# A change to a kernel

A Trainium2 kernel in Tile for eight cores. Each change is traced through the code before it is run; then its result is given, and at the end why.

## The inputs

From the reference program:

~~~python
D_MODEL = 2048
BATCH = 1
SEQ = 256
DEPTH = 2
CTX_LEN = 256
GRID_W = 64
Q_BLOCK = 128
ROPE_THETA = 10000.0
EPS = 1e-6
GQA_HEADS = 8
GQA_KV_HEADS = 2
GQA_GROUP = GQA_HEADS // GQA_KV_HEADS
GQA_HEAD_DIM = 128
GQA_WIDTH = GQA_HEADS * GQA_HEAD_DIM
MLA_HEADS = 8
MLA_NOPE_DIM = 128
MLA_ROPE_DIM = 64
MLA_QK_DIM = MLA_NOPE_DIM + MLA_ROPE_DIM
MLA_V_DIM = 128
MLA_Q_RANK = 512
MLA_KV_RANK = 512
MLA_WIDTH = MLA_HEADS * MLA_V_DIM
D_MIX = GQA_WIDTH + MLA_WIDTH
IN_SIZES = (GQA_WIDTH, GQA_KV_HEADS * GQA_HEAD_DIM, GQA_KV_HEADS * GQA_HEAD_DIM, GQA_WIDTH,
            MLA_Q_RANK, MLA_KV_RANK, MLA_ROPE_DIM, MLA_WIDTH)
D_IN = GQA_WIDTH + 2 * GQA_KV_HEADS * GQA_HEAD_DIM + GQA_WIDTH + MLA_Q_RANK + MLA_KV_RANK + MLA_ROPE_DIM + MLA_WIDTH
kernel_name = "hybrid_gqa_mla_prefix_dit"
_drawn_inputs = setup_float32
def setup_float32(seed: int = 0) -> dict:
    key = jax.random.key(0)
    ks = jax.random.split(key, 16)
    f = jnp.float32
    nrm = lambda k, shape, s: jax.random.normal(k, shape, f) * s
    return {
        "x": nrm(ks[0], (BATCH, SEQ, D_MODEL), 1.0),
        "c": nrm(ks[1], (BATCH, D_MODEL), 1.0),
        "ctx": nrm(ks[2], (BATCH, CTX_LEN, D_MODEL), 1.0),
        "c_ctx": nrm(ks[3], (D_MODEL,), 1.0),
        "w_ada": nrm(ks[4], (DEPTH, D_MODEL, 3 * D_MODEL), 0.5 * D_MODEL ** -0.5),
        "b_ada": nrm(ks[5], (DEPTH, 3 * D_MODEL), 0.01),
        "norm_g": 1.0 + nrm(ks[6], (DEPTH, D_MODEL), 0.02),
        "w_in": nrm(ks[7], (DEPTH, D_MODEL, D_IN), D_MODEL ** -0.5),
        "q_gain": 1.0 + nrm(ks[8], (DEPTH, GQA_HEAD_DIM), 0.02),
        "k_gain": 1.0 + nrm(ks[9], (DEPTH, GQA_HEAD_DIM), 0.02),
        "cq_gain": 1.0 + nrm(ks[10], (DEPTH, MLA_Q_RANK), 0.02),
        "ckv_gain": 1.0 + nrm(ks[11], (DEPTH, MLA_KV_RANK), 0.02),
        "w_uq": nrm(ks[12], (DEPTH, MLA_Q_RANK, MLA_HEADS * MLA_QK_DIM), MLA_Q_RANK ** -0.5),
        "w_ukv": nrm(ks[13], (DEPTH, MLA_KV_RANK, MLA_HEADS * (MLA_NOPE_DIM + MLA_V_DIM)), MLA_KV_RANK ** -0.5),
        "w_out": nrm(ks[14], (DEPTH, D_MIX, D_MODEL), D_MIX ** -0.5),
        "final_g": 1.0 + nrm(ks[15], (D_MODEL,), 0.02),
    }
def setup_float32(seed=0):
    import zlib
    import numpy as np
    out = dict(_drawn_inputs(seed))
    spreads = {}
    factors = {'ctx': 3.851,
     'b_ada': 8.0,
     'norm_g': 8.0,
     'q_gain': 8.0,
     'k_gain': 8.0,
     'cq_gain': 8.0,
     'ckv_gain': 8.0,
     'w_uq': 3.664,
     'final_g': 2.746}
    for name, (base, spread) in spreads.items():
        noise = np.random.default_rng([zlib.crc32(name.encode()), seed]).standard_normal(out[name].shape)
        drawn = base * np.exp(spread * noise) if base else spread * noise
        out[name] = __import__('jax').numpy.asarray(drawn.astype(out[name].dtype))
    for name, factor in factors.items():
        out[name] = (out[name] * factor).astype(out[name].dtype)
    return out
def setup_inputs():
    return {k: jnp.asarray(v).astype(jnp.bfloat16) for k, v in setup_float32(0).items()}
~~~

## The kernel

This version passes the check below. Parts that the changes do not touch are left out, as marked.

~~~python
from contextlib import ExitStack
import numpy as np
import concourse.bass as bass
from concourse import mybir
F32 = mybir.dt.float32
F32R = mybir.dt.float32r
F16 = mybir.dt.float16
BF16 = mybir.dt.bfloat16
AF = mybir.ActivationFunctionType
ALU = mybir.AluOpType
AX = mybir.AxisListType
D = 2048
EPS = 1e-6
KT = D // 128
GRID_W = 64
OFF_Q, OFF_KV, OFF_G, OFF_C, OFF_KR, OFF_M = 0, 1024, 1536, 2560, 3584, 3648
def input_shard_spec():
    return {}
def _rope_tables(rot_dim, n=256):
    rows = n // GRID_W
    row = np.repeat(np.arange(rows, dtype=np.float64), GRID_W)
    col = np.tile(np.arange(GRID_W, dtype=np.float64), rows)
    nf = rot_dim // 4
    inv = 10000.0 ** (-np.arange(nf, dtype=np.float64) / nf)
    ang = np.concatenate([row[:, None] * inv[None], col[:, None] * inv[None]], axis=-1)
    cos, sin = np.cos(ang).T, np.sin(ang).T
    return (
        np.concatenate([cos, cos], 0).astype(np.float32),
        np.concatenate([-sin, sin], 0).astype(np.float32),
    )
def _swap(n):
    m = np.zeros((n, n), np.float32)
    h = n // 2
    for i in range(n):
        m[i, (i + h) % n] = 1.0
    return m
def kernel(tc, ins, outs):
    nc = tc.nc
    out = outs[0]
    V, S, PE, G = nc.vector, nc.scalar, nc.tensor, nc.gpsimd
    pid = nc.partition_id()
    half = pid // 4
    with ExitStack() as es:
# ... lines 44 to 50 left out
        pat = es.enter_context(tc.psum_pool(name="pat", bufs=2))
        pbs = es.enter_context(tc.psum_pool(name="pbs", bufs=1))
        def mmp(shape, name="mm"):
            return pmm.tile(shape, F32, name=name, tag="mm")
        def ssp(shape, name="ss"):
            return pss.tile(shape, F32, name=name, tag="ss")
        def atp(shape, name="at"):
            return pat.tile(shape, F32, name=name, tag="at")
        ada_all = [big.tile([128, 8, 8], F32, name=f"ada_all{l}") for l in range(2)]
        c_all = big.tile([128, 8, 2, 512], F16, name="c_all")
        cs_all = big.tile([8, 512], F32R, name="cs_all")
        kv_all = big.tile([128, 8, 2, 320], F16, name="kv_all")
        y_all = [[big.tile([128, 8, 256], F16, name=f"y_all{j}{hd}") for hd in range(2)] for j in range(2)]
        h_full = big.tile([128, 2, 16, 256], F16, name="h_full")
        x_all = [h_full[:, j, :, :].rearrange("p (r b) f -> p r (b f)", b=2) for j in range(2)]
        xs_all = [big.tile([8, 256], F32R, name=f"xs_all{j}") for j in range(2)]
        f_all = [y_all[0][t][:] for t in range(2)]
        fs_all = [big.tile([128, 8, 1], F32, name=f"fs_all{t}") for t in range(2)]
# ... lines 69 to 73 left out
        def send(pairs):
            sem = next(sems)
            tot = 0
            for dst, src, pat_ in pairs:
                tot += cc.remote_dma_broadcast_einops(dst, src, remote_sem=sem, repeat=pat_)
            cc.wait_inc(sem, tot, acquire=[d for d, _, _ in pairs])
        ET = mybir.EngineType
        ms = tc.manual_schedule(engines={ET.PE, ET.Activation, ET.DVE})
        ms.__enter__()
        c_sb = const.tile([128, 2, 16], BF16, name="c_sb")
        S.dma_start(out=c_sb[:, 0, :], in_=ins["c_ctx"][:].rearrange("(p k) -> p k", k=16))
        S.dma_start(out=c_sb[:, 1, :], in_=ins["c"][0, :].rearrange("(p k) -> p k", k=16))
# ... lines 86 to 96 left out
        def compact(tab):
            t3 = tab.reshape(tab.shape[0], GRID_W and 4, GRID_W)
            h = tab.shape[0] // 2
            nf = h // 2
            r, c = np.ones((tab.shape[0], 4), np.float32), np.ones((tab.shape[0], GRID_W), np.float32)
            for o in (0, h):
                r[o:o + nf] = t3[o:o + nf, :, 0]
                c[o + nf:o + h] = t3[o + nf:o + h, 0, :]
            return np.concatenate([r, c], 1)
        def packed(parts, name, eng):
# ... lines 107 to 112 left out
            t = const.tile(list(arr.shape), F32, name=name)
# ... lines 114 to 119 left out
        row1 = const.tile([20, 128], BF16, name="row1")
        row2 = const.tile([9, 256], BF16, name="row2")
        x_t = [big.tile([128, D], BF16, name=f"x_t{t}", tag=f"x_t{t}") for t in range(4)]
        def load_x(t):
            src = ins["ctx"][0, t * 128:(t + 1) * 128, :] if t < 2 else ins["x"][0, (t - 2) * 128:(t - 1) * 128, :]
            nc.sync.dma_start(out=x_t[t][:], in_=src)
        load_x(0)
        identf, flag_, sel_, *ctabs = packed([np.eye(128), flags, selc] + [compact(t_) for t_ in (c128, s128, c64, s64)], "pack0", S)
        S.dma_start(out=row2[0:6, :], in_=ins["b_ada"][:, :].rearrange("l (s c) -> (l s) c", s=3)[:, bass.ds(pid * 256, 256)])
        S.dma_start(out=row2[6:8, :], in_=ins["norm_g"][:, bass.ds(pid * 256, 256)])
        S.dma_start(out=row2[8:9, :], in_=ins["final_g"][bass.ds(pid * 256, 256)].rearrange("(o d) -> o d", o=1))
        G.dma_start(out=row1[0:2, :], in_=ins["q_gain"][:, :])
        G.dma_start(out=row1[2:4, :], in_=ins["k_gain"][:, :])
        G.dma_start(out=row1[4:12, :], in_=ins["cq_gain"][:, :].rearrange("l (k d) -> (l k) d", d=128))
        G.dma_start(out=row1[12:20, :], in_=ins["ckv_gain"][:, :].rearrange("l (k d) -> (l k) d", d=128))
        S.preload_act_table_set("natural_log_exp_and_others")
        gates = {"src": None}
        def gate(t):
            if gates["src"] is not None:
                G.tensor_copy(t[0:1, 0, 0:1], gates["src"])
            return t
        def load_ada(l, which, ws):
            wa = ins["w_ada"][l, :, :].rearrange("(p k) (s c) -> p k s c", k=16, s=3)
            for s in which:
                if s == 2:
                    ws[s] = []
                    for hh in range(2):
                        t = gate(big.tile([128, 8, 256], BF16, name=f"wgate{l}{hh}", tag=f"x_t{2 + hh}"))
                        nc.sync.dma_start(out=t[:], in_=wa[:, hh * 8:(hh + 1) * 8, s, bass.ds(pid * 256, 256)])
                        ws[s].append(t)
                    continue
                t = gate(wpool.tile([128, 16, 256], BF16, name=f"wada{s}_{l}", tag=f"wada{s}"))
                nc.sync.dma_start(out=t[:], in_=wa[:, :, s, bass.ds(pid * 256, 256)])
                ws[s] = t
            return ws
        def load_win(l, names, d):
            wr = ins["w_in"][l, :, :].rearrange("(k p) n -> p k n", p=128)
            shapes = {
                "c": (OFF_C + pid * 128, 128),
                "kv": (OFF_KV + (pid % 4) * 128, 128),
                "kr": (OFF_KR, 64),
                "q": (OFF_Q + pid * 128, 128),
                "g": (OFF_G + pid * 128, 128),
                "m": (OFF_M + pid * 128, 128),
            }
            for nm in names:
                off, n = shapes[nm]
                t = gate(wpool.tile([128, 16, n], BF16, name=f"w{nm}{l}", tag=f"w{nm}"))
                nc.sync.dma_start(out=t[:], in_=wr[:, :, bass.ds(off, n)] if nm != "kr" else wr[:, :, off:off + n])
                d[nm] = t
            return d
        def load_mla(l):
            a = gate(wpool.tile([128, 4, 192], BF16, name=f"wuq{l}", tag="wuq"))
            nc.sync.dma_start(out=a[:], in_=ins["w_uq"][l, :, :].rearrange("(k p) n -> p k n", p=128)[:, :, bass.ds(pid * 192, 192)])
            b = gate(wpool.tile([128, 4, 256], BF16, name=f"wukv{l}", tag="wukv"))
            nc.sync.dma_start(out=b[:], in_=ins["w_ukv"][l, :, :].rearrange("(k p) n -> p k n", p=128)[:, :, bass.ds(pid * 256, 256)])
            return a, b
        def load_wout(l):
            ts = []
            for hd in range(2):
                t = gate(big.tile([128, 8, 256], BF16, name=f"wout{l}{hd}", tag=f"x_t{hd}"))
                nc.sync.dma_start(out=t[:], in_=ins["w_out"][l, hd * 1024:(hd + 1) * 1024, :].rearrange("(k p) n -> p k n", p=128)[:, :, bass.ds(pid * 256, 256)])
                ts.append(t)
            return ts
        wada0 = load_ada(0, (1,), {})
        load_ada(0, (0,), wada0)
        ident = const.tile([128, 128], BF16, name="ident")
        V.tensor_copy(ident[:], identf)
        ident16 = const.tile([128, 128], F16, name="ident16")
        V.tensor_copy(ident16[:], identf)
        onesb = const.tile([128, 128], BF16, name="onesb")
        V.memset(onesb[:], 1.0)
        onesf = const.tile([128, 128], F32, name="onesf")
        V.memset(onesf[:], 1.0)
        onesr = const.tile([128, 128], F32R, name="onesr")
        V.tensor_copy(onesr[:], onesf[:])
        onesD = const.tile([8, 128], F32R, name="onesD")
        V.tensor_scalar(onesD[:], onesf[0:8, :], 1.0 / D, None, op0=ALU.mult)
        sel = const.tile([8, 2, 128], F32R, name="selr")
        G.tensor_copy(sel[:], sel_[0:8, :].rearrange("p (s o) -> p s o", o=1).to_broadcast([8, 2, 128]))
        swap = const.tile([128, 128], F32, name="swap")
        swap64t = const.tile([64, 64], F32, name="swap64")
# ... lines 202 to 206 left out
        for i_, n_ in enumerate((128, 128, 64, 64)):
            t = const.tile([n_, 256], F32, name=f"tab{i_}")
# ... lines 209 to 214 left out
        epst = const.tile([128, 1], F32, name="epst")
# ... lines 216 to 219 left out
        sil = const.tile([128, 3, 32], F32, name="sil")
# ... lines 221 to 225 left out
        sce = const.tile([128, 16, 2, 2], F16, name="sce")
# ... lines 227 to 229 left out
        col2 = const.tile([128, 2, 9], F32, name="col2")
        def col2_mm():
            colp = atp([128, 64], "colp")
            for b in range(2):
                PE.matmul(colp[:, b * 9:(b + 1) * 9], row2[:, b * 128:(b + 1) * 128], ident[0:9, 0:9], start=True, stop=True)
            V.tensor_copy(col2[:], colp[:, 0:18].rearrange("p (b n) -> p b n", b=2))
            V.tensor_scalar(col2[:, :, 1:6:3], col2[:, :, 1:6:3], 1.0, None, op0=ALU.add)
        sce_t = {"t": sce}
        gbc = const.tile([128, 2, 256], F32, name="gbc")
        def bcast(i, col):
            gbp = atp([128, 256], "gbp")
            for b in range(2):
                dgg = wk.tile([128, 128], F32R, name="dgg", tag="f1kr", bufs=2)
                V.tensor_scalar(dgg[:], identf, col(b), None, op0=ALU.mult)
                PE.matmul(gbp[:, b * 128:(b + 1) * 128], onesr[:], dgg[:], start=True, stop=True)
            V.tensor_copy(gbc[:, i, :], gbp[:])
        def ada_part(s, ws):
            return ada_part2(ada_part1(s, ws, atp([128, 2, 4], "adap")))
        def ada_part1(s, ws, ps):
            for b in range(2):
                for k in range(16):
                    w_ = ws[s][:, k, :] if s < 2 else ws[s][k // 8][:, k % 8, :]
                    PE.matmul(ps[:, b, :], w_[:, b * 128:(b + 1) * 128], sce_t["t"][:, k, :, :].rearrange("p h j -> p (h j)"), start=(k == 0), stop=(k == 15))
            return ps
        def ada_part2(ps):
            sb = sm.tile([128, 2, 4], F32, name="adas", tag="adas")
            V.tensor_copy(sb[:], ps[:])
            return sb
        s_own = [None, None]
        def ada_sc(l, ws, pss_=None):
            msg = msg0 if l == 0 else const.tile([128, 2, 2, 2], F32, name=f"ada_msg{l}")
            for s, o in ((0, 1), (1, 0)):
                p = ada_part(s, ws) if pss_ is None else pss_[s]
                for b in range(2):
                    V.scalar_tensor_tensor(msg[:, b, o, :], p[:, b, 0:2], col2[:, b, l * 3 + s:l * 3 + s + 1], p[:, b, 2:4], op0=ALU.add, op1=ALU.add)
                    if s == 1:
                        V.tensor_scalar(msg[:, b, o, :], msg[:, b, o, :], col2[:, b, 6 + l:7 + l], None, op0=ALU.mult)
            s_own[l] = msg
            send([(ada_all[l][:], msg[:].rearrange("p b s j -> p (b s j)"), "R p f -> S p R f")])
        def ada_gate(l, ps):
            t = const.tile([128, 2, 2], F32, name=f"gate{l}")
            p = ada_part2(ps)
            for b in range(2):
                V.scalar_tensor_tensor(t[:, b, :], p[:, b, 0:2], col2[:, b, l * 3 + 2:l * 3 + 3], p[:, b, 2:4], op0=ALU.add, op1=ALU.add)
            return t
        msg0 = const.tile([128, 2, 2, 2], F32, name="ada_msg0")
        s_own[0] = msg0
        gates["src"] = None
        xo = big.tile([128, 4, 256], BF16, name="xo")
        def aview(l):
            return ada_all[l][:].rearrange("p r (b s j) -> p (r b) s j", b=2, s=2)
        def shift_cols(l, late=None):
            t = const.tile([128, 16, 2, 2], F16, name=f"shf{l}")
            if late is not None:
                S.copy(t[0:1, 0, 0, 0:1], late)
            a = aview(l)[:, :, 1, :]
            S.copy(t[:, :, 0, :], a)
            V.tensor_tensor(t[:, :, 1, :], a, t[:, :, 0, :], op=ALU.subtract)
            return t
        def rstd_into(r, ps, scale=1.0, pw=-0.5):
            S.activation(r, ps, AF.Ln, scale=scale, bias=epst[:])
            S.activation(r, r, AF.Exp, scale=pw)
        rbc = big.tile([128, 2, 256], F32, name="rbc")
        rflat = rbc[:].rearrange("p j f -> p (j f)")
        xlo = big.tile([128, 2, 16, 256], BF16, name="xlo", tag="xlo")
        h16 = xlo[:].bitcast(F16)
        def xt(t, eng):
            j, tt = t // 2, t % 2
            for k4 in range(4):
                ps = (mmp if k4 % 2 else ssp)([128, 4, 128], "xtp")
                for kk in range(4):
                    k = k4 * 4 + kk
                    PE.matmul(ps[:, kk, :], x_t[t][:, k * 128:(k + 1) * 128], ident[:], start=True, stop=True)
                dst = xlo[:, j, k4 * 4:k4 * 4 + 4, tt * 128:(tt + 1) * 128]
                (S.copy if eng[k4] == "S" else V.tensor_copy)(dst, ps[:])
        ssq = const.tile([128, 4], F32, name="ssq")
        ssqs = [ssq[:, t:t + 1] for t in range(4)]
        def rows_stat(t):
            junk = y_all[t // 2][t % 2][:].rearrange("p k f -> p (k f)")
            S.activation(junk, x_t[t][:], AF.Square, accum_out=ssqs[t])
# ... lines 310 to 313 left out
        ada_sc(0, wada0)
        gates["src"] = s_own[0][0:1, 1, 0, 1:2]
        wada1 = {}
        win0 = load_win(0, ("c", "q", "kv", "kr"), {})
        krtab = np.zeros((64, 8, 2, 64), np.float32)
        krtab[:, 0:4, 0] = 1.0
# ... lines 320 to 322 left out
        krt = const.tile([64, 2, 64], F32, name="krt")
        nc.sync.dma_start(out=krt[:], in_=nc.inline_tensor(krtab, name="krtab_d")[:, bass.ds(pid, 1), :, :].squeeze(1))
        load_win(0, ("g",), win0)
        gates["src"] = None
        load_ada(1, (1, 0), wada1)
        a0 = aview(0)
        asp = const.tile([128, 4, 16, 2], F32, name="asp")
# ... lines 330 to 333 left out
        def hk(E, k):
            for s_, dst in ((2, lambda k: h_full[:, :, k, :]), (3, hlo)):
                for j in range(2):
                    o, i, c_ = dst(k)[:, j, :], xlo[:, j, k, :], asp[:, s_, k, j:j + 1]
                    if E is S:
                        S.activation(o, i, AF.Copy, scale=c_)
                    else:
                        E.tensor_scalar(o, i, c_, None, op0=ALU.mult)
        hls = {}
        def hlo(k):
            i = k // 4
            if i not in hls:
                hls[i] = big.tile([128, 2, 4, 256], F16, name=f"hl{i}", tag=f"x_t{i}")
            return hls[i][:, :, k % 4, :]
        def h16k(E, k):
            for j in range(2):
                o, i, c_ = h16[:, j, k, :], xlo[:, j, k, :], a0[:, k, 0, j:j + 1]
                if E is S:
                    S.activation(o, i, AF.Copy, scale=c_)
                else:
                    E.tensor_scalar(o, i, c_, None, op0=ALU.mult)
        def rstd_dg(ts):
            for t in ts:
                dg = wk.tile([128, 128], F32, name="dg", tag="f1k", bufs=4)
                V.tensor_scalar(dg[:], identf, ssqs[t], None, op0=ALU.mult)
                dgs[t] = dg
        def rstd_mm(ts):
            if "rp" not in hold:
                hold["rp"] = atp([128, 512], "rxp")
            for t in ts:
                PE.matmul(hold["rp"][:, t * 128:(t + 1) * 128], onesf[:], dgs[t][:], start=True, stop=True)
        dgs = {}
        hold = {}
        flag = const.tile([128, 3], F32, name="flag")
        G.tensor_copy(flag[:], flag_.rearrange("p (r f) -> p r f", f=3)[:, bass.ds(pid, 1), :].squeeze(1))
        kg = const.tile([128, 2], F32, name="kg")
        cose = const.tile([128, 256], F32, name="cose")
        G.tensor_scalar(cose[:], cos128, 1.0, flag[:, 2:3], op0=ALU.subtract, op1=ALU.mult)
        col1 = const.tile([128, 24], F32, name="col1")
        def col1_mm():
            colq = atp([128, 24], "colq")
            PE.matmul(colq[:, 0:20], row1[:], ident[0:20, 0:20], start=True, stop=True)
            V.tensor_copy(col1[:, 0:20], colq[:, 0:20])
            PE.matmul(colq[:, 20:24], swap128, col1[:, 0:4], start=True, stop=True)
            V.tensor_copy(col1[:, 20:24], colq[:, 20:24])
            V.tensor_scalar(kg[:], col1[:, 2:4], 1.0, flag[:, 1:2], op0=ALU.subtract, op1=ALU.mult)
            V.tensor_scalar(kg[:], kg[:], 1.0, None, op0=ALU.add)
        def make_tabs(l):
            qt = const.tile([128, 2, 256], F32, name=f"qtab{l}", tag="qtab")
            kt = const.tile([128, 2, 256], F32, name=f"ktab{l}", tag="ktab")
            cg = const.tile([128, 1], F32, name=f"cgain{l}")
            V.tensor_copy(cg[:], col1[:, bass.ds(pid + half * 4 + (4 + 4 * l), 1)])
            E = G if l == 0 else V
            E.tensor_scalar(kt[:, 0, :], cose[:], 1.0, kg[:, l:l + 1], op0=ALU.add, op1=ALU.mult)
            E.tensor_scalar(kt[:, 1, :], sin128, flag[:, 2:3], col1[:, 22 + l:23 + l], op0=ALU.mult, op1=ALU.mult)
            E.tensor_scalar(qt[:, 0, :], cos128, col1[:, l:l + 1], None, op0=ALU.mult)
            E.tensor_scalar(qt[:, 1, :], sin128, col1[:, 20 + l:21 + l], None, op0=ALU.mult)
            return qt, kt, cg
        swr = const.tile([128, 128], F32R, name="swr")
        G.tensor_copy(swr[:], swap128)
        kvm = const.tile([128, 2, 320], F16, name="kvm")
        G.memset(kvm[64:128, :, 256:320], 0.0)
        def biases(bsum, win, shf, pb, names):
            ids = []
            for nm in names:
                i = ("c", "kv", "kr", "q", "g", "m").index(nm)
                ids.append(i)
                m = 64 if nm == "kr" else 128
                for k in range(KT):
                    PE.matmul(pb[:m, i, :], win[nm][:, k, :m], shf[:, k, :, :].rearrange("p h j -> p (h j)"), start=(k == 0), stop=(k == KT - 1))
            for m, lo_, hi_ in ((128, 0, 2), (64, 2, 3), (128, 3, 6)):
                g_ = [i for i in ids if lo_ <= i < hi_]
                if not g_:
                    continue
                lo_, hi_ = g_[0], g_[-1] + 1
                braw = sm.tile([128, 6, 4], F32, name="braw", tag="braw", bufs=2)
                V.tensor_copy(braw[:m, lo_:hi_, :], pb[:m, lo_:hi_, :])
                V.tensor_tensor(bsum[:m, lo_:hi_, :], braw[:m, lo_:hi_, 0:2], braw[:m, lo_:hi_, 2:4], op=ALU.add)
        win1 = {}
        bsum0 = const.tile([128, 6, 2], F32, name="bsum0")
        bsum1 = const.tile([128, 6, 2], F32, name="bsum1")
        xT = big.tile([128, 2, 512], F32, name="xT")
        xn = big.tile([128, 2, 256], F32, name="xn")
        def jv(ap):
            return ap.rearrange("p (j f) -> p j f", f=256)
# ... lines 419 to 422 left out
        class Layer:
            def __init__(L, l, win, bsum, tabs):
                L.l, L.win, L.bsum = l, win, bsum
                L.qtab, L.ktab, L.cgain = tabs
                L.lo = 0 if l == 0 else 256
                L.nq = 512 - L.lo
                L.hl = l == 0
                L.nhl = 2 if L.hl else 1
                L.tok_q = lambda h, k: h[:, l:2, k, :]
                L.cm = wk.tile([128, 2, 512], F16, name="cm", tag="cm")
                L.gs = {}
                L.PT = {}
                L.ym = [[wk.tile([128, 256], F16, name=f"ym{j}{hd}", tag=f"ym{j}{hd}") for hd in range(2)] for j in range(2)]
            def buf(L, i):
                if L.hl:
                    return h_full[:].bitcast(F32).rearrange("p j k f -> p (j k f)")[:, i * 512:(i + 1) * 512]
                if "scr" not in hold:
                    hold["scr"] = big.tile([128, 8, 512], F32, name="scr", tag="xlo")
                return hold["scr"][:, i, :]
            def gemm(L, ps, nm, tok, src, ks=range(KT), first=True, last=True):
                m = 64 if nm == "kr" else 128
                for k in ks:
                    PE.matmul(ps, L.win[nm][:, k, :m], tok(src, k), start=(first and k == 0), stop=(last and k == KT - 1))
            def gate_mm(L, nm, ks):
                if nm not in L.gs:
                    L.gs[nm] = (mmp if nm == "m" else ssp)([128, 512], "gp")
                L.gemm(jv(L.gs[nm][:, :L.nq]), nm, L.tok_q, h16 if L.hl else h_full, ks)
            def gate_pre(L, nm, b0):
                V.tensor_tensor(L.buf(b0)[:, L.lo:], L.gs[nm][:, :L.nq], rflat[:, L.lo:], op=ALU.mult)
            def gate_neg(L, nm="gm"):
                if "nb" not in L.__dict__:
                    L.nb = sm.tile([128, 2, 2], F32, name="gnb", tag="gnb", bufs=1)
                for n_ in nm:
                    i = "gm".index(n_)
                    V.tensor_scalar(L.nb[:, i, :], L.bsum[:, 4 + i, :], -1.0, None, op0=ALU.mult)
            def gate_act1(L, nm, b0, b1):
                gu, ge = L.buf(b0), L.buf(b1)
                for j in range(L.l, 2):
                    js = slice(j * 256, (j + 1) * 256)
                    S.activation(ge[:, js], gu[:, js], AF.Exp, scale=-1.0, bias=L.nb[:, "gm".index(nm), j:j + 1])
            def gate_act2(L, nm, b0, b1):
                ge = L.buf(b1)
                S.activation(ge[:, L.lo:], ge[:, L.lo:], AF.Ln, bias=onesf[:, 0:1])
                S.activation(ge[:, L.lo:], ge[:, L.lo:], AF.Exp, scale=-1.0)
            def gate_fin(L, nm, b0, b1):
                t = wk.tile([128, 512], F16, name="gs" + nm, tag="gs" + nm)
                for j in range(L.l, 2):
                    js = slice(j * 256, (j + 1) * 256)
                    V.scalar_tensor_tensor(t[:, js], L.buf(b0)[:, js], L.bsum[:, 4 + "gm".index(nm), j:j + 1], L.buf(b1)[:, js], op0=ALU.add, op1=ALU.mult)
                L.gs[nm] = t
            def c_pre(L):
                L.U = wk.tile([128, 512], F32, name="U", tag="f2k", bufs=4)
                L.csq = wk.tile([128, 512], F32R, name="csq", tag="f2k", bufs=4)
                L.bcg = sm.tile([128, 2], F32, name="bcg", tag="bcg", bufs=1)
                V.tensor_scalar(L.bcg[:], L.bsum[:, 0, :], L.cgain[:], None, op0=ALU.mult)
            def c_evacj(L, j):
                js = slice(j * 256, (j + 1) * 256)
                V.tensor_tensor(L.U[:, js], L.cp[:, js], rflat[:, js], op=ALU.mult)
                S.activation(L.cm[:, 0, js], L.U[:, js], AF.Identity, scale=L.cgain[:], bias=L.bcg[:, j:j + 1])
            def c_sq(L):
                for j in range(2):
                    js = slice(j * 256, (j + 1) * 256)
                    S.activation(L.csq[:, js], L.U[:, js], AF.Square, bias=L.bsum[:, 0, j:j + 1])
            def c_lo(L):
                for j in range(2):
                    js = slice(j * 256, (j + 1) * 256)
                    lo_ = wk.tile([128, 256], F32, name="clo", tag="f1k", bufs=4)
                    V.tensor_scalar(lo_[:], L.U[:, js], L.cgain[:], L.bcg[:, j:j + 1], op0=ALU.mult, op1=ALU.add)
                    V.tensor_tensor(L.cm[:, 1, js], lo_[:], L.cm[:, 0, js], op=ALU.subtract)
            def c_evac1(L):
                L.c_pre()
                V.tensor_tensor(L.U[:], L.cp[:], rflat, op=ALU.mult)
                for j in range(2):
                    js = slice(j * 256, (j + 1) * 256)
                    S.activation(L.cm[:, 0, js], L.U[:, js], AF.Identity, scale=L.cgain[:], bias=L.bcg[:, j:j + 1])
                L.c_sq()
                L.c_lo()
            def c_send(L):
                csp = atp([128, 512], "csp") if L.hl else pbs.tile([128, 512], F32, name="csp", tag="pb")
                PE.matmul(csp[0:1, :], onesr[:, 0:1], L.csq[:], start=True, stop=True)
                csr = wk.tile([1, 512], F32R, name="csr", tag="f2k", bufs=4)
                S.copy(csr[:], csp[0:1, :])
                send([
                    (c_all[:, :, 0:L.nhl, :], L.cm[:, 0:L.nhl, :], "R p h f -> S p R h f"),
                    (cs_all[:], csr[:], "R p f -> S (R p) f"),
                ])
            def kv_evac1(L):
                ku = L.ku = wk.tile([128, 256], F32 if L.hl else F32R, name="ku", tag="f1k" if L.hl else "f1kr", bufs=4 if L.hl else 2)
                V.tensor_tensor(ku[:], L.kvp[:], rbc[:, bass.ds(half, 1), :].squeeze(1), op=ALU.mult)
                V.tensor_scalar(ku[:], ku[:], L.bsum[:, 1, bass.ds(half, 1)], None, op0=ALU.add)
                L.ksq = wk.tile([128, 256], F32R, name="ksq", tag="f1kr", bufs=2)
                S.activation(L.ksq[:], ku[:], AF.Square)
                kru = L.kru = wk.tile([128, 64], F32, name="kru", tag="kru")
                V.tensor_tensor(kru[:64, :], L.krp[:64, :], rflat[:64, bass.ds(pid * 64, 64)], op=ALU.mult)
                V.tensor_scalar(kru[:64, :], kru[:64, :], L.bsum[:64, 2, bass.ds(half, 1)], None, op0=ALU.add)
            def kv_mid(L):
                L.kst = atp([128, 256], "kst")
                PE.matmul(L.kst[:], onesr[:], L.ksq[:], start=True, stop=True)
                L.krot = atp([128, 320], "krot")
                PE.matmul(L.krot[:, 0:256], swap128 if L.hl else swr[:], L.ku[:], start=True, stop=True)
                PE.matmul(L.krot[:64, 256:320], swap64, L.kru[:64, :], start=True, stop=True)
            def kv_evac2(L):
                ku, kru = L.ku, L.kru
                krs = wk.tile([128, 256], F32, name="krs", tag="f1k", bufs=4)
                rstd_into(krs[:], L.kst[:], scale=1.0 / 128, pw=flag[:, 0:1])
                V.tensor_tensor(ku[:], ku[:], L.ktab[:, 0, :], op=ALU.mult)
                kt2 = wk.tile([128, 256], F32, name="kt2", tag="f1k", bufs=4)
                V.tensor_tensor(kt2[:], L.krot[:, 0:256], L.ktab[:, 1, :], op=ALU.mult)
                V.tensor_tensor(ku[:], ku[:], kt2[:], op=ALU.add)
                krt2 = wk.tile([128, 64], F32, name="krt2", tag="krt2")
                V.tensor_tensor(kru[:64, :], kru[:64, :], krt[:, 0, :], op=ALU.mult)
                V.tensor_tensor(krt2[:64, :], L.krot[:64, 256:320], krt[:, 1, :], op=ALU.mult)
                if L.hl:
                    V.tensor_tensor(ku[:], ku[:], krs[:], op=ALU.mult)
                    S.copy(kvm[:, 0, 0:256], ku[:])
                    V.tensor_tensor(kru[:64, :], kru[:64, :], krt2[:64, :], op=ALU.add)
                    S.copy(kvm[:64, 0, 256:320], kru[:64, :])
                    V.tensor_tensor(kvm[:, 1, 0:256], ku[:], kvm[:, 0, 0:256], op=ALU.subtract)
                    V.tensor_tensor(kvm[:64, 1, 256:320], kru[:64, :], kvm[:64, 0, 256:320], op=ALU.subtract)
                else:
                    V.tensor_tensor(kvm[:64, 0, 256:320], kru[:64, :], krt2[:64, :], op=ALU.add)
                    V.tensor_tensor(kvm[:, 0, 0:256], ku[:], krs[:], op=ALU.mult)
                send([(kv_all[:, :, 0:L.nhl, :], kvm[:, 0:L.nhl, :], "R p h f -> S p R h f")])
            def q_evac1(L):
                lo = L.lo
                L.qu = L.buf(0)
                qu = L.qu
                V.tensor_tensor(qu[:, lo:], L.qp[:, :L.nq], rflat[:, lo:], op=ALU.mult)
                for j in range(L.l, 2):
                    V.tensor_scalar(qu[:, j * 256:(j + 1) * 256], qu[:, j * 256:(j + 1) * 256], L.bsum[:, 3, j:j + 1], None, op0=ALU.add)
                L.qsq = wk.tile([128, 512], F32R, name="qsq", tag="f2k", bufs=4)
                S.activation(L.qsq[:, lo:], qu[:, lo:], AF.Square)
                L.qT = wk.tile([128, 2, 512], F16, name="qT", tag="qT")
                if L.hl:
                    S.activation(L.qT[:, 0, 0:256], qu[:, 0:256], AF.Copy, scale=col1[:, 0:1])
                    V.scalar_tensor_tensor(L.qT[:, 1, 0:256], qu[:, 0:256], col1[:, 0:1], L.qT[:, 0, 0:256], op0=ALU.mult, op1=ALU.subtract)
            def q_mid(L):
                L.stp = atp([128, 4, 2], "stp")
                for t in range(L.lo // 128, 4):
                    PE.matmul(L.stp[:, t, :], L.qsq[:, t * 128:(t + 1) * 128], onesr[:, 0:2], start=True, stop=True)
                L.qrot = atp([128, 256], "rot")
                PE.matmul(L.qrot[:], swap128, L.qu[:, 256:512], start=True, stop=True)
            def q_evac2(L):
                t0 = L.lo // 128
                L.sq = sm.tile([128, 4, 1], F32, name="sq", tag="sq", bufs=1)
                S.activation(L.sq[:, t0:, :], L.stp[:, t0:, 0:1], AF.Ln, scale=1.0 / 128, bias=epst[:])
                S.activation(L.sq[:, t0:, :], L.sq[:, t0:, :], AF.Exp, scale=-0.5)
                L.rope(L.qT[:, :, 256:512], L.qu[:, 256:512], L.qrot[:], 128, L.qtab[:, 0, :], L.qtab[:, 1, :])
                V.tensor_scalar(L.sq[:, t0:, :], L.sq[:, t0:, :], 128 ** -0.5, None, op0=ALU.mult)
            def rope(L, dst, src, rp, n, cosT, sinT):
                t2 = wk.tile([128, 256], F32, name="rt2", tag="f1k", bufs=4)
                V.tensor_tensor(src, src, cosT, op=ALU.mult)
                V.tensor_tensor(t2[:n, :], rp, sinT, op=ALU.mult)
                if L.hl:
                    V.tensor_tensor(t2[:n, :], src, t2[:n, :], op=ALU.add)
                    S.copy(dst[:, 0, :], t2[:n, :])
                    V.tensor_tensor(dst[:, 1, :], t2[:n, :], dst[:, 0, :], op=ALU.subtract)
                else:
                    V.tensor_tensor(dst[:, 0, :], src, t2[:n, :], op=ALU.add)
            def stats(L):
                rkp = atp([128, 512], "rkp")
                PE.matmul(rkp[:], sel[:, 1, :], cs_all[:], start=True, stop=True)
                L.rckv = L.buf(1)
                rstd_into(L.rckv, rkp[:])
            def stats2(L):
                stc = atp([128, 4, 2], "stc")
                for t in range(4):
                    PE.matmul(stc[:, t, :], cs_all[:, t * 128:(t + 1) * 128], sel[:, :, 0], start=True, stop=True)
                L.scq = sm.tile([128, 4, 2], F32, name="scq", tag="scq", bufs=1)
                rstd_into(L.scq[:], stc[:])
                L.sqm = sm.tile([128, 4, 1], F32, name="sqm", tag="sqm", bufs=1)
                V.tensor_scalar(L.sqm[:], L.scq[:, :, 0:1], 192 ** -0.5, None, op0=ALU.mult)
            def v_copy(L):
                L.vraw = wk.tile([128, 2, 256], F16, name="vraw", tag="vraw")
                V.tensor_copy(L.vraw[:], kvv[:, bass.ds(half + 2, 1), :, 0, 0:256].squeeze(1))
            def v_mm(L):
                vflat = L.vraw[:].rearrange("p a f -> p (a f)")
                vp = atp([128, 4, 128], "vp")
                for t in range(4):
                    PE.matmul(vp[:, t, :], vflat[:, t * 128:(t + 1) * 128], ident16[:], start=True, stop=True)
                L.vg = wk.tile([128, 4, 128], F16, name="vg", tag="vg")
                S.copy(L.vg[:], vp[:])
            def up(L, ps, w, c0, n0, part=(0, 1)):
                its = [(h, kk) for h in range(L.nhl) for kk in range(4)]
                n = len(its)
                for i in range(n * part[0] // 2, n * (part[1] + 1) // 2):
                    h, kk = its[i]
                    PE.matmul(ps, w(kk), c_all[:, c0 + kk, h, n0:512], start=(i == 0), stop=(i == n - 1))
            def kn_mm(L):
                L.knp = mmp([128, 512], "knp")
                L.up(L.knp[:], lambda kk: L.wukv[:, kk, 0:128], 4, 0)
            def kn_evac(L):
                L.kn = wk.tile([128, 2, 512], F16, name="kn", tag="kn")
                if L.hl:
                    L.knf = L.buf(2)
                    V.tensor_tensor(L.knf, L.knp[:], L.rckv, op=ALU.mult)
                    S.copy(L.kn[:, 0, :], L.knf)
                else:
                    V.tensor_tensor(L.kn[:, 0, :], L.knp[:], L.rckv, op=ALU.mult)
            def kn_lo(L):
                G.tensor_tensor(L.kn[:, 1, :], L.knf, L.kn[:, 0, :], op=ALU.subtract)
            def qr_mm(L):
                L.qrp = pbs.tile([128, 512], F32, name="qrp", tag="pb")
                L.up(L.qrp[:64, :L.nq], lambda kk: L.wuq[:, kk, 128:192], 0, L.lo)
            def qr_evac(L):
                L.qr0 = L.buf(3)
                L.qr = wk.tile([64, 2, 512], F16, name="qr", tag="qr")
                S.copy(L.qr0[:64, L.lo:], L.qrp[:64, :L.nq])
            def qn_mm(L, part):
                if part[0] == 0:
                    L.qnp = mmp([128, 512], "qnp")
                L.up(L.qnp[:, :L.nq], lambda kk: L.wuq[:, kk, 0:128], 0, L.lo, part)
            def qn_evac(L):
                L.qn = wk.tile([128, 2, 512], F16, name="qn", tag="cm")
                S.copy(L.qn[:, 0, L.lo:], L.qnp[:, :L.nq])
                if L.hl:
                    V.tensor_tensor(L.qn[:, 1, L.lo:], L.qnp[:, :L.nq], L.qn[:, 0, L.lo:], op=ALU.subtract)
            def qr_mid(L):
                L.rrot = mmp([128, 256], "rot")
                PE.matmul(L.rrot[:64, :], swap64, L.qr0[:64, 256:512], start=True, stop=True)
            def qr_rope(L):
                if L.hl:
                    S.copy(L.qr[:, 0, 0:256], L.qr0[:64, 0:256])
                    V.tensor_tensor(L.qr[:, 1, 0:256], L.qr0[:64, 0:256], L.qr[:, 0, 0:256], op=ALU.subtract)
                L.rope(L.qr[:, :, 256:512], L.qr0[:64, 256:512], L.rrot[:64, :], 64, cos64, sin64)
            def vm_mm(L):
                L.vmp = pbs.tile([128, 4, 128], F32, name="vmp", tag="pb")
                for t in range(4):
                    for kk in range(4):
                        PE.matmul(L.vmp[:, t, :], c_all[:, 4 + kk, 0, t * 128:(t + 1) * 128], L.wukv[:, kk, 128:256], start=(kk == 0), stop=(kk == 3))
            def vm_evac(L):
                L.vm = wk.tile([128, 4, 128], F16, name="vm", tag="vm")
                V.tensor_tensor(L.vm[:], L.vmp[:], L.scq[:, :, 1:2].to_broadcast([128, 4, 128]), op=ALU.mult)
        class Unit:
            def __init__(u, L, hd, j, tt):
                u.L, u.hd, u.j, u.t, u.tt = L, hd, j, j * 2 + tt, tt
                u.nkv = 256 if j == 0 else 512
                u.nb = u.nkv // 128
            def score(u):
                L = u.L
# ... lines 663 to 673 left out
            def soft(u):
                L = u.L
                sp = u.sp[:].rearrange("p a f -> p (a f)")[:, :u.nkv]
                sc = L.sq[:, u.t, :] if u.hd == 0 else L.sqm[:, u.t, :]
                nm = sm.tile([128, 1], F32, name="nm", tag="nm")
                V.tensor_reduce(nm[:], sp, axis=AX.X, op=ALU.max, negate=True)
                nbias = sm.tile([128, 1], F32, name="nbias", tag="nbias")
                V.tensor_tensor(nbias[:], nm[:], sc, op=ALU.mult)
                u.P = wk.tile([128, 512], F16, name="P", tag="P", bufs=3)
                u.sume = sm.tile([128, 1], F32, name="sume", tag="sume")
                S.activation(u.P[:, :u.nkv], sp, AF.Exp, scale=sc, bias=nbias[:], accum_out=u.sume[:])
            def norm(u):
                ri = sm.tile([128, 1], F32, name="ri", tag="ri")
                V.reciprocal(ri[:], u.sume[:])
                u.dgp = wk.tile([128, 128], F16, name="dgp", tag="dgp", bufs=2)
                V.tensor_scalar(u.dgp[:], ident16[:], ri[:], None, op0=ALU.mult)
            def trans(u):
                u.ptp = atp([128, 4, 128], "ptp")
                for b in range(u.nb):
                    PE.matmul(u.ptp[:, b, :], u.P[:, b * 128:(b + 1) * 128], u.dgp[:], start=True, stop=True)
            def pcopy(u, E=None):
                key = (u.hd, u.j)
                if u.tt == 0:
                    u.L.PT[key] = wk.tile([128, 4, 256], F16, name="PT", tag="PT", bufs=2)
                dst = u.L.PT[key][:, :u.nb, u.tt * 128:(u.tt + 1) * 128]
                (V.tensor_copy if (u.tt == 0 or E is V) else S.copy)(dst, u.ptp[:, :u.nb, :])
            def pcopy2(u):
                dst = u.L.PT[(u.hd, u.j)]
                h_ = u.nb // 2
                ts_ = slice(u.tt * 128, (u.tt + 1) * 128)
                V.tensor_copy(dst[:, :h_, ts_], u.ptp[:, :h_, :])
                S.copy(dst[:, h_:u.nb, ts_], u.ptp[:, h_:u.nb, :])
            def av(u):
                L = u.L
                PT, vv = L.PT[(u.hd, u.j)], L.vg if u.hd == 0 else L.vm
                u.opx = atp([128, 512], "op")
                u.op = u.opx[:, 0:256]
                for b in range(u.nb):
                    PE.matmul(u.op, vv[:, b, :], PT[:, b, :], start=(b == 0), stop=(b == u.nb - 1))
            def out(u):
                y = u.L.ym[u.j][u.hd]
                V.tensor_tensor(y[:], u.op, u.L.gs["gm"[u.hd]][:, u.j * 256:(u.j + 1) * 256], op=ALU.mult)
                send([(y_all[u.j][u.hd][:], y[:], "R p f -> S p R f")])
        def xop(bs):
            for b in bs:
                ps = ssp([128, 512], "xop")
                for t in range(4):
                    PE.matmul(ps[:, t * 128:(t + 1) * 128], xo[:, t, b * 128:(b + 1) * 128], ident[:], start=True, stop=True)
                S.copy(xT[:, b, :], ps[:])
        ops = {}
        def outp(hd, j, b):
            if hd == 0:
                ops[j, b] = (mmp if j == 0 else ssp)([128, 256], "wop")
            ps = ops[j, b]
            for r in range(8):
                PE.matmul(ps[:], hold["wout0"][hd][:, r, b * 128:(b + 1) * 128], y_all[j][hd][:, r, :], start=(hd == 0 and r == 0), stop=(hd == 1 and r == 7))
        def loads_mla0():
            gates["src"] = L.cm[0:1, 1, 511:512]
            L.wuq, L.wukv = load_mla(0)
            gates["src"] = None
        def loads0():
            gates["src"] = kvm[0:1, 1, 256:257]
            load_win(0, ("m",), win0)
            gates["src"] = None
            nc.sync.dma_start(out=xo[:, 0:2, :], in_=ins["ctx"][0, :, :].rearrange("(t p) d -> p t d", p=128)[:, :, bass.ds(pid * 256, 256)])
            nc.sync.dma_start(out=xo[:, 2:4, :], in_=ins["x"][0, :, :].rearrange("(t p) d -> p t d", p=128)[:, :, bass.ds(pid * 256, 256)])
            load_ada(0, (2,), wada0)
            hold["wout0"] = load_wout(0)
            load_win(1, ("c", "kv", "kr", "q"), win1)
        def loads_a(src):
            gates["src"] = src
            hold["mla1"] = load_mla(1)
            load_win(1, ("g",), win1)
            gates["src"] = None
        def loads2():
            gates["src"] = kvm[0:1, 0, 0:1]
            load_ada(1, (2,), wada1)
            hold["wout1"] = load_wout(1)
            gates["src"] = None
        col1_mm()
        tabs0 = make_tabs(0)
        xt(1, "VVVS")
        rows_stat(1)
        shf0 = const.tile([128, 16, 2, 2], F16, name="shf0")
        S.copy(shf0[:, :, 0, :], a0[:, :, 1, :])
        xt(2, "VSVS")
        xt(3, "VSVS")
# ... lines 761 to 767 left out
        def gk(ps, nm, tok, ks):
            m = 64 if nm == "kr" else 128
            for k in ks:
                for src in (h_full[:, :, k, :], hlo(k)):
                    n_ = cnt.get(nm, 0)
                    cnt[nm] = n_ + 1
                    PE.matmul(ps, win0[nm][:, k, :m], tok(src), start=(n_ == 0), stop=(n_ == 31))
        def gc(*ks):
            gk(jv(cp[:]), "c", lambda h: h, ks)
        def gq(*ks):
            gk(jv(qp[:]), "q", lambda h: h, ks)
        cnt = {}
        pb = pbs.tile([128, 6, 4], F32, name="pb", tag="pb")
# ... lines 781 to 806 left out
        gq(1)
        biases(bsum0, win0, shf0, pb, ("c",))
        gc(8)
        gq(2)
# ... lines 811 to 813 left out
        L = Layer(0, win0, bsum0, tabs0)
        L.cp, L.qp = cp, qp
        L.kvp = mmp([128, 256], "kvp")
        L.krp = ssp([128, 64], "krp")
# ... lines 818 to 823 left out
        for k in range(10, 16):
            h16k(G, k)
        biases(bsum0, win0, shf0, pb, ("kv", "kr"))
        gk(L.kvp[:], "kv", lambda h: h[:, bass.ds(half, 1), :].squeeze(1), range(16))
        gk(L.krp[:64, :], "kr", lambda h: h[:, bass.ds(half, 1), bass.ds((pid % 4) * 64, 64)].squeeze(1), range(16))
        L.c_send()
        L.kv_evac1()
# ... lines 831 to 836 left out
        L.stats2()
        biases(bsum0, win0, shf0, pb, ("q", "g"))
        L.q_evac1()
        L.gate_mm("g", range(10))
# ... lines 841 to 845 left out
        U = [Unit(L, hd, j, tt) for hd in range(2) for j in range(2) for tt in range(2)]
# ... lines 847 to 860 left out
        U[1].pcopy()
        biases(bsum0, win0, shf0, pb, ("m",))
        L.kn_evac()
        U[3].score()
# ... lines 865 to 887 left out
        U[3].out()
        loads_a(L.ym[1][0][0:1, 0:1])
        L.gate_mm("m", range(8, 16))
        L.gate_pre("m", 6)
# ... lines 892 to 912 left out
        U[6].pcopy()
        U[5].out()
        outp(0, 0, 0)
        U[7].norm()
        U[7].trans()
        outp(0, 0, 1)
        U[7].pcopy2()
        U[7].av()
        U[7].out()
        gates["src"] = L.ym[1][1][0:1, 0:1]
        load_win(1, ("m",), win1)
        gates["src"] = None
        xop((0,))
        outp(0, 1, 0)
        apb = pbs.tile([128, 6, 4], F32, name="apb", tag="pb")
        ada_part1(1, wada1, apb[:, 0:2, :])
        outp(0, 1, 1)
        xop((1,))
        ada_part1(0, wada1, apb[:, 2:4, :])
        adas1 = const.tile([128, 6, 4], F32, name="adas1")
        V.tensor_copy(adas1[:, 0:4, :], apb[:, 0:4, :])
        ada_sc(1, wada1, [adas1[:, 2:4, :], adas1[:, 0:2, :]])
        xm = [wk.tile([128, 2, 256], F16, name="xm", tag=("vraw", "vg")[j]) for j in range(2)]
        xq = {}
        def xo1(j, b, done=False):
            xs_ = xT[:, b, j * 256:(j + 1) * 256]
            if not done:
                outp(1, j, b)
            V.scalar_tensor_tensor(xs_, ops[j, b][:], hold["gate0"][:, b, j:j + 1], xs_, op0=ALU.mult, op1=ALU.add)
            xq[j, b] = wk.tile([128, 256], BF16, name="xq", tag="xq", bufs=3)
            S.activation(xq[j, b][:], xs_, AF.Square)
            V.tensor_scalar(xm[j][:, b, :], xs_, s_own[1][:, b, 0, j:j + 1], None, op0=ALU.mult)
        def xsend(j):
            xsp = atp([128, 256], "xsp")
            for b in range(2):
                PE.matmul(xsp[0:1, :], onesb[:, 0:1], xq[j, b][:], start=(b == 0), stop=(b == 1))
            xr = wk.tile([1, 256], F32R, name="xr", tag="f1kr", bufs=2)
            V.tensor_copy(xr[:], xsp[0:1, :])
            send([
                (x_all[j], xm[j][:].rearrange("p b f -> p (b f)"), "R p f -> S p R f"),
                (xs_all[j][:], xr[:], "R p f -> S (R p) f"),
            ])
        outp(1, 0, 0)
        hold["gate0"] = ada_gate(0, ada_part1(2, wada0, atp([128, 2, 4], "adap")))
        xo1(0, 0, True)
        xo1(0, 1)
        xo1(1, 0)
        xsend(0)
        xo1(1, 1)
        shf1 = shift_cols(1)
        pb = pbs.tile([128, 6, 4], F32, name="pb", tag="pb")
        biases(bsum1, win1, shf1, pb, ("c",))
        xsend(1)
        biases(bsum1, win1, shf1, pb, ("kv", "kr", "q", "g", "m"))
        def xnt():
            for tt in range(2):
                ps = mmp([128, 2, 128], "xnp")
                for b in range(2):
                    PE.transpose(ps[:, b, :], xT[:, b, 256 + tt * 128:256 + (tt + 1) * 128], identf)
                V.tensor_copy(xn[:, tt, :], ps[:].rearrange("p b f -> p (b f)"))
        L = Layer(1, win1, bsum1, make_tabs(1))
        L.wuq, L.wukv = hold["mla1"]
        def rx(j):
            rp = atp([128, 256], "rxp")
            PE.matmul(rp[:], onesD[:], xs_all[j][:], start=True, stop=True)
            rstd_into(rbc[:, j, :], rp[:])
        L.cp = mmp([128, 512], "cp")
        L.kvp = mmp([128, 256], "kvp")
        L.krp = ssp([128, 64], "krp")
        L.c_pre()
        rx(0)
        L.gemm(L.cp[:, 0:256], "c", lambda h, k: h[:, 0, k, :], h_full)
        rx(1)
        L.c_evacj(0)
        L.gemm(L.cp[:, 256:512], "c", lambda h, k: h[:, 1, k, :], h_full)
        L.c_evacj(1)
        L.gemm(L.kvp[:], "kv", tok_kv, h_full)
        L.gemm(L.krp[:64, :], "kr", tok_kr, h_full)
        L.kv_evac1()
        L.c_sq()
        L.qp = ssp([128, 512], "qp")
        L.gemm(jv(L.qp[:, :256]), "q", L.tok_q, h_full, ks=range(0, 8))
        L.kv_mid()
        L.c_send()
        L.gemm(jv(L.qp[:, :256]), "q", L.tok_q, h_full, ks=range(8, 16))
        L.kv_evac2()
        loads2()
        L.q_evac1()
        L.stats()
        L.stats2()
        L.kn_mm()
        L.q_mid()
        L.qr_mm()
        L.qn_mm((0, 1))
        L.kn_evac()
        L.q_evac2()
        L.qr_evac()
        A = [Unit(L, 0, 1, tt) for tt in range(2)]
        M = [Unit(L, 1, 1, tt) for tt in range(2)]
# ... lines 1012 to 1059 left out
        def fout(hd, tt):
            if hd == 0:
                fps[tt] = ssp([128, 256], "fop")
            ps = fps[tt]
            for r in range(8):
                PE.matmul(ps[:], y_all[1][hd][:, r, tt * 128:(tt + 1) * 128], wout1[hd][:, r, :], start=(hd == 0 and r == 0), stop=(hd == 1 and r == 7))
            if hd == 0:
                return
            tmp = wk.tile([128, 256], F32, name="ftmp", tag="f1k", bufs=4)
            V.tensor_tensor(tmp[:], ps[:], gbc[:, 0, :], op=ALU.mult)
            V.tensor_tensor(xn[:, tt, :], tmp[:], xn[:, tt, :], op=ALU.add)
        fout(0, 0)
        fout(0, 1)
        for tt in range(2):
            fout(1, tt)
            tmp = xn[:, tt, :]
            fst = sm.tile([128, 1], F32, name="fst", tag="fst")
            fj = wk.tile([128, 256], BF16, name="fj", tag="xq", bufs=3)
            S.activation(fj[:], tmp, AF.Square, accum_out=fst[:])
            fm = wk.tile([128, 256], F16, name="fm", tag=("vraw", "vg")[tt])
# ... lines 1080 to 1084 left out
        for tt in range(2):
            fs = sm.tile([128, 1], F32, name="fsum", tag="fsum")
            V.tensor_reduce(fs[:], fs_all[tt][:].rearrange("p r o -> p (r o)"), axis=AX.X, op=ALU.add)
            rstd_into(fs[:], fs[:], scale=1.0 / D)
            ot = big.tile([128, D], BF16, name="ot", tag=f"x_t{tt}")
# ... lines 1090 to 1095 left out
~~~

## The check

Each version is built for the chip and then run in the instruction-level simulator with its race detector on. The run must end, and the outputs must be finite and agree with the reference within bounds. A version can fail by a data race, a semaphore race, a deadlock, NaN or inf, wrong values, a read of memory that it has not written, or a refusal by the build. The simulator fills memory that was never written with NaN and refuses most reads of bytes that still belong to an earlier tile. Tile gives a tile its slot at its first write; tiles of one tag take their slots in the order in which the code first writes them, while other ready work may be reordered; a deadlock over slots is found when the kernel is built.

## Change 1, to the kernel above

~~~diff
--- before.py
+++ after.py
@@ -136,7 +136,7 @@
         gates = {"src": None}
         def gate(t):
             if gates["src"] is not None:
-                G.tensor_copy(t[0:1, 0, 0:1], gates["src"])
+                (S.copy if gates.get("act") else G.tensor_copy)(t[0:1, 0, 0:1], gates["src"])
             return t
         def load_ada(l, which, ws):
             wa = ins["w_ada"][l, :, :].rearrange("(p k) (s c) -> p k s c", k=16, s=3)
@@ -919,9 +919,9 @@
         U[7].pcopy2()
         U[7].av()
         U[7].out()
-        gates["src"] = L.ym[1][1][0:1, 0:1]
+        gates["src"], gates["act"] = L.ym[1][1][0:1, 0:1], True
         load_win(1, ("m",), win1)
-        gates["src"] = None
+        gates["src"] = gates["act"] = None
         xop((0,))
         outp(0, 1, 0)
         apb = pbs.tile([128, 6, 4], F32, name="apb", tag="pb")
@@ -956,14 +956,14 @@
         hold["gate0"] = ada_gate(0, ada_part1(2, wada0, atp([128, 2, 4], "adap")))
         xo1(0, 0, True)
         xo1(0, 1)
+        shf1 = shift_cols(1)
         xo1(1, 0)
         xsend(0)
         xo1(1, 1)
-        shf1 = shift_cols(1)
         pb = pbs.tile([128, 6, 4], F32, name="pb", tag="pb")
         biases(bsum1, win1, shf1, pb, ("c",))
         xsend(1)
-        biases(bsum1, win1, shf1, pb, ("kv", "kr", "q", "g", "m"))
+        biases(bsum1, win1, shf1, pb, ("kv", "kr"))
         def xnt():
             for tt in range(2):
                 ps = mmp([128, 2, 128], "xnp")
@@ -985,6 +985,7 @@
         rx(1)
         L.c_evacj(0)
         L.gemm(L.cp[:, 256:512], "c", lambda h, k: h[:, 1, k, :], h_full)
+        biases(bsum1, win1, shf1, pb, ("q",))
         L.c_evacj(1)
         L.gemm(L.kvp[:], "kv", tok_kv, h_full)
         L.gemm(L.krp[:64, :], "kr", tok_kr, h_full)
@@ -998,6 +999,8 @@
         L.kv_evac2()
         loads2()
         L.q_evac1()
+        pb2 = pbs.tile([128, 6, 4], F32, name="pb2", tag="pb")
+        biases(bsum1, win1, shf1, pb2, ("g", "m"))
         L.stats()
         L.stats2()
         L.kn_mm()
~~~

### Trace

1. The hunks in order.
 - `gate`: the one-element copy runs on `S.copy` when `gates["act"]` is truthy, otherwise on `G.tensor_copy`.
 - Before `load_win(1, ("m",), win1)`: sets `act`. Touches tag `wm`, source `L.ym[1][1]`, then both keys become None.
 - `shift_cols(1)` moves ahead of `xo1(1, 0)`. Reads `ada_all[1]`, writes `shf1`.
 - The second `biases` call shrinks to `kv`, `kr` (indices 1, 2 of `pb`).
 - `q` (index 3 of `pb`) goes after the second half of the `cp` gemm.
 - New `pb2`, pool `pbs`, tag `pb`, bufs 1, takes `g`, `m` (indices 4, 5) after `q_evac1`.

2. Is the ACT gate legal? `ym` is F16 in SBUF, `w{nm}` is BF16 in SBUF, both one element on partition 0. ScalarE reads and writes SBUF, and `S.copy(t[0:1, 0, 0, 0:1], late)` has the same argument form. `gates.get("act")` gives None before the key exists, so all earlier gates stay on GpSimd; the reset restores that before `loads2`.

3. Does ACT block for ever at that copy? The source is written by `U[7].out()` on DVE, which needs `av` on PE, which needs `pcopy2`, half of it `S.copy`. All stand earlier on ACT, PE and DVE. The slot of `wm` needs the layer 0 readers, among them `biases(..., ("m",))` and `L.gate_mm("m", range(8, 16))`, also earlier on PE. The DMA then overwrites the same element, a write after write that Tile gives a semaphore. No later instruction is needed, so no cycle.

4. Can the moved `shift_cols` read `ada_all[1]` too soon, or wait across cores? The bytes come from `ada_sc(1, ...)`, whose `send` ends in `cc.wait_inc(sem, tot, acquire=...)`, earlier in the code. Its message comes from `adas1`, filled on DVE from `apb`. That needs `wada1`, `sce` and `col2`, none of them derived from the layer 0 output or `xsend`. Every core can therefore issue the message before any core stalls at the shift. Some lines of `cc` setup are left out; the dependency needs none of them.

5. Does the move let a remote write arrive earlier? `x_all` views `h_full`, which layer 0 uses as scratch. `xsend(0)` now has the shift in front of it on ACT and DVE, so it can only go out later; the matmuls of `outp(1, 1, 0)` still precede `xsp` on PE. No guard on that memory is removed.

6. Who writes each bias before its read? `c_pre` reads `bsum[:, 0]`, from the `c` call. `kv_evac1` reads indices 1 and 2, from the `kv`, `kr` call. `q_evac1` reads index 3, from the call before `c_evacj(1)`. Indices 4 and 5 are read in `gate_neg` and `gate_fin`; printed code calls neither in layer 1 before the new call. Later calls fall in lines 1012 to 1059, left out but after it.

7. Run the slices inside `biases`. For `kv`, `kr`, ids are [1, 2]: 128 rows of 1:2, then 64 rows of 2:3. For `q`, [3] gives 3:4. For `g`, `m`, [4, 5] gives 4:6. Each `braw` reads exactly what its matmuls wrote, so unwritten columns 0:4 of `pb2` are never touched. `braw` now has five uses over two slots, each released by the following DVE add.

8. Do the accumulation groups disturb each other? By the Trainium skill's PSUM page, a starting matmul clears bits over its bank and quadrants, not data. Each 16-trip group ends at `k == KT - 1` before the next begins in that bank. Values of finished columns survive. The `q` group starts after the `kv`, `kr` copies; Tile serializes PE and DVE on one bank.

9. Follow tag `pb` through its single slot: `apb`, `pb`, `csp`, `pb2`, `qrp`. The last `pb` read, the `q` `braw` copy, precedes `c_send`. `csp` is released by `S.copy(csr[:], csp[0:1, :])`, before `pb2`. `qrp` waits for the `g`, `m` copy on DVE, which waits only for the `pb2` matmuls. A `q` call after `c_send` would have been circular; it stands before it. The order is acyclic.

10. Are weights still held? `wg` and `wm` of layer 1 have no printed successor under their tags, and `shf1` is in `const`. `loads2` reuses other tags. The new matmuls need only loads issued before.

11. No fault is left. The riskiest new access is `pb2` in the one-slot pool between `csp` and `qrp`; the `csr` copy and the DVE `braw` copy close its two ends. The forecast is a pass, with the unprinted tail of layer 1 as the remaining doubt.

Verdict before the run: it passes the check (chance of passing: 88 in 100).

### Result

The version passed the check.

## Why change 1 passed

A near version deadlocked:

~~~text
concourse.bass_interp.DeadlockException: Deadlock detected!
Tile csp_1723 (needed by I-1724, InstMatmult from kernel.py::502) is waiting for a slot of tag 'pb' of pool 'pbs' (bufs=1); all of that tag's slots are held by pb_1518.
If the tiles on a line above must be live at the same time, raise bufs= for their tag or give some of them another tag.
Core 0, ins I-1726, InstTensorCopy from kernel.py::504 deadlocked waiting for instruction I-1724, InstMatmult from kernel.py::502 to complete in instruction I-1726
[cut]
~~~

From that version to this one:

~~~diff
--- before.py
+++ after.py
@@ -1000,5 +1000,6 @@
         loads2()
         L.q_evac1()
-        biases(bsum1, win1, shf1, pb, ("g", "m"))
+        pb2 = pbs.tile([128, 6, 4], F32, name="pb2", tag="pb")
+        biases(bsum1, win1, shf1, pb2, ("g", "m"))
         L.stats()
         L.stats2()
~~~

The place most likely to break is the one-slot pool: `pbs = es.enter_context(tc.psum_pool(name="pbs", bufs=1))`. In layer 1 its tag `pb` is taken by `pb`, then by `csp` inside `c_send`, then by `qrp`. The change moves the `g` and `m` bias matmuls past `L.c_send()`.

If they kept writing `pb`, that tile could not be released before `csp`. PE would stop at the `csp` matmul, which needs the slot, while the matmuls that finish `pb` stand behind it on the manually scheduled PE queue.

The near version did exactly this, with `biases(bsum1, win1, shf1, pb, ("g", "m"))` after `L.q_evac1()`. Its message says `csp_1723` waits for tag `pb` of `pbs` (bufs=1), held by `pb_1518`; I-1726, likely the `csr` copy, waits for I-1724.

The line that keeps this version right is `pb2 = pbs.tile([128, 6, 4], F32, name="pb2", tag="pb")`. The last use of `pb` is then the `("q",)` call, before `c_send`. `S.copy(csr[:], csp[0:1, :])` ends `csp`, `pb2` follows, and its `braw` copy frees the slot for `qrp`. The bound comes from the code, the slot rule from the check's text, the wait and the tile that holds the slot from the message, and the cycle from the order of the PE work in the code. Behaviour on a chip: not run.

The trace in hindsight. The forecast was right. Step 9 decided it: it ordered `apb`, `pb`, `csp`, `pb2`, `qrp` and noted that a `q` call after `c_send` would be circular; the near version's message shows the same fault for the `g` and `m` call on `pb`.

One phrase in step 9 is false: the `g`, `m` copy "waits only for the `pb2` matmuls". It also needs a `braw` slot (bufs=2), released by an earlier DVE add, and follows the DVE work of `q_evac1`. The conclusion stands. Step 5 argues too broadly that `xsend(0)` can only go out later: that holds for its `xr` part, while `xm[0]` is complete after `xo1(0, 1)`, before the moved shift. That part does not become ready earlier either, so no guard is lost.

The five `braw` uses recount correctly: one for `c`, two for `kv` and `kr`, one for `q`, one for `g` with `m`. Step 6 rested partly on left-out lines for the readers of indices 4 and 5. The pass settles, in the simulator, that doubt, the ACT gate and the moved shift.

To carry over. When a change moves some writes of a tile in a one-slot tag past another user of that tag on a manually scheduled engine, check that the old tile's last use precedes that user and that the moved work takes a new tile afterwards.
